# A change to a kernel

A Trainium2 kernel in raw Bass. Each change is traced through the code before it is run; then its result is given, and at the end why.

## The inputs

From the reference program:

~~~python
D_MODEL = 1024
BATCH = 1
SEQ = 128
DEPTH = 2
DEC_BATCH = 1
DEC_SEQ = 512
PAST_LEN = 128
GRID_W = 64
HEAD_DIM = 64
AXIS_DIM = HEAD_DIM // 2
GQA_HEADS = 8
GQA_KV_HEADS = 2
DIFF_HEADS = 4
FOURIER_GROUPS = 4
FOURIER_GROUP_DIM = 128
FOURIER_WIDTH = FOURIER_GROUPS * FOURIER_GROUP_DIM
GQA_WIDTH = GQA_HEADS * HEAD_DIM
GQA_KV_WIDTH = GQA_KV_HEADS * HEAD_DIM
DIFF_QK_WIDTH = DIFF_HEADS * 2 * HEAD_DIM
DIFF_V_WIDTH = DIFF_HEADS * 2 * HEAD_DIM
N_BRANCHES = 3
IN_WIDTH = (FOURIER_WIDTH + GQA_WIDTH + 2 * GQA_KV_WIDTH + 2 * DIFF_QK_WIDTH
            + DIFF_V_WIDTH + N_BRANCHES * D_MODEL)
N_EXPERTS = 16
N_EXPERT_GROUPS = 4
EXPERTS_PER_GROUP = N_EXPERTS // N_EXPERT_GROUPS
TOP_K = 2
D_EXPERT = 256
ROPE_THETA = 10000.0
Q_BLOCK = 128
EPS = 1e-6
kernel_name = 'hybrid_fourier_gqa_diffattn_moe_prefix_dit_step'
F32 = jnp.float32
~~~

The reference program's inputs, by name, type and shape:

~~~text
x_prompt: float32 [1, 128, 1024]
x_sample: float32 [1, 512, 1024]
cache_gqa_k: float32 [1, 2, 128, 2, 64]
cache_gqa_v: float32 [1, 2, 128, 2, 64]
cache_diff_k: float32 [1, 2, 128, 4, 2, 64]
cache_diff_v: float32 [1, 2, 128, 4, 128]
c: float32 [1, 1024]
c_ctx: float32 [1024]
norm1_g: float32 [2, 1024]
w_mod: float32 [2, 1024, 6144]
b_mod: float32 [2, 6144]
w_in: float32 [2, 1024, 5888]
gqa_q_norm: float32 [2, 64]
gqa_k_norm: float32 [2, 64]
diff_lambda: float32 [2, 4, 64]
diff_subln_g: float32 [2, 128]
w_fourier: float32 [2, 512, 1024]
w_gqa_o: float32 [2, 512, 1024]
w_diff_o: float32 [2, 512, 1024]
w_out: float32 [2, 1024, 1024]
norm2_g: float32 [2, 1024]
w_router: float32 [1024, 16]
router_bias: float32 [16]
w_e_gate: float32 [2, 16, 1024, 256]
w_e_up: float32 [2, 16, 1024, 256]
w_e_down: float32 [2, 16, 256, 1024]
final_norm_g: float32 [1024]
~~~

## The kernel

This version passes the check below. Parts that the changes do not touch are left out, as marked.

~~~python
from contextlib import ExitStack
import numpy as np
import concourse.bass as bass
from concourse import mybir
F32 = mybir.dt.float32
F32R = mybir.dt.float32r
ALU = mybir.AluOpType
ACT = mybir.ActivationFunctionType
AX = mybir.AxisListType
P = 128
D = 1024
KD = D // P
DEPTH = 2
N_PROMPT, N_SAMPLE, N_PAST = 128, 512, 128
TOK = N_PROMPT + N_SAMPLE
TT = TOK // P
HALF = TOK // 2
# ... lines 18 to 20 left out
FG, FGD = 4, 128
BW = 512
IN_COLS = 2816
WC = 256
NE, NG, EPG = 16, 4, 4
DE = 256
EPS = 1e-6
NH = 3
CH_QG, CH_KVG, CH_QD, CH_KD, CH_VD, CH_GATE = 2, 4, 5, 7, 9, 11
N_WIN = CH_GATE
N_STREAM = N_WIN + 12 + 4
SCALE = HD ** -0.5
# ... lines 33 to 37 left out
GROUP = 10
PAD = 2 * GROUP - 2
def build(nc, a, debug=None):
    names = set()
    with ExitStack() as ctx:
        ctx.enter_context(nc.allow_non_contiguous_dma(reason="small strided loads"))
        base = (nc.sbuf_base + 63) // 64 * 64
        def at(name, shape, off, dt=F32):
            assert name not in names and off % 32 == 0
            names.add(name)
            return nc.alloc_sbuf_tensor_at(name, shape, dt, offset=base + off)
        K = 1024
        x_T = at("x_T", [P, KD, TOK], 0)
        h_hi = at("h_hi", [P, KD, TOK], 20 * K, F32R)
        h_lo = at("h_lo", [P, KD, TOK], 40 * K, F32R)
        o = 60 * K
        ident = at("ident", [P, P], o)
        ones = at("ones", [P, P], o + 512)
        cond_T = at("cond_T", [P, KD, 2], o + 1024)
        mod_T = [at(f"mod_T{i}", [P, 48, 2], off) for i, off in enumerate((o + 1088, o + 3072))]
        gain_T = at("gain_T", [P, 16], o + 1472)
        mul1 = at("mul1", [P, KD, 2], o + 1536)
# ... lines 60 to 68 left out
        eps = at("eps", [P, 1], o + 1664)
# ... lines 70 to 72 left out
        Z = o + 3840
        Z = (Z + 63) // 64 * 64
        LIMIT = nc.sbuf_usable_end - base
        psum = ctx.enter_context(nc.psum_tensor("psum", [P, 8, 512], F32))
        def pair(n):
            return psum[:, 2 * (n % 4):2 * (n % 4) + 2, :]
# ... lines 79 to 81 left out
        def sem(name):
            s = ctx.enter_context(nc.semaphore(name))
            sems.append(s)
            return s
# ... lines 86 to 90 left out
        n_t, n_h, n_hi, n_lo = (sem(x) for x in ("norm_scaled", "norm_h", "norm_hi", "norm_lo"))
# ... lines 92 to 114 left out
        def modulate_act(act, h, mul, shift, kc):
            act.wait_ge(n_t, kc + 1)
            for s, (c0, c1) in enumerate(((0, N_PROMPT), (N_PROMPT, TOK))):
                act.activation(h[:, kc % NH, c0:c1], h[:, kc % NH, c0:c1], ACT.Identity,
                               bias=shift[:, kc, s:s + 1], scale=mul[:, kc, s:s + 1]).then_inc(n_h, 1)
        def modulate_dve(dve, h, rstd):
            for kc in range(KD + 1):
                if kc < KD:
                    if kc >= NH:
                        dve.wait_ge(n_lo, kc - NH + 1)
                    dve.tensor_tensor(h[:, kc % NH, :], x_T[:, kc, :], rstd[:, :], ALU.mult).then_inc(n_t, 1)
                if kc >= 1:
                    dve.wait_ge(n_h, 2 * kc)
                    dve.tensor_copy(h_hi[:, kc - 1, :], h[:, (kc - 1) % NH, :]).then_inc(n_hi, 1)
# ... lines 129 to 132 left out
        def mm_split(pe, out, st_hi, st_lo, mv_hi, mv_lo, start, stop):
            for n, (st, mv) in enumerate(((st_hi, mv_hi), (st_hi, mv_lo), (st_lo, mv_hi))):
                for q, dst in enumerate(out):
                    mm = pe.matmul(dst, st, mv[q], start=start and n == 0, stop=stop and n == 2)
            return mm
        def add_gated(dve, f, src, gate, done):
            parts = ((0, 0, 0, P), (1, 0, P, HALF), (1, 1, 0, HALF))
# ... lines 140 to 209 left out
        m_0, m_c, m_mm, m_ev, m_tr, m_cp, m_done, m_l, m_sg, s_row, s_lay = (sem(x) for x in (
            "cond_pad_cleared", "cond_pad_ready", "mod_product", "mod_evacuated", "mod_turned", "mod_kept", "mod_done", "lambda_step",
            "subln_gain", "gain_rows_loaded", "layer_small_loaded"))
        M = Z
        raw = [at(f"raw{i}", [P, KD, WC], M + 8 * K * i) for i in range(2)]
        whi = [at(f"whi{i}", [P, KD, WC], M + 16 * K + 8 * K * i, F32R) for i in range(2)]
        wlo = [at(f"wlo{i}", [P, KD, WC], M + 32 * K + 8 * K * i, F32R) for i in range(2)]
# ... lines 217 to 223 left out
        R = M + 63 * K
        assert R + 25 * K <= LIMIT, (R + 25 * K, LIMIT)
        u_T = at("u_T", [P, FG, TOK], M + 10 * K)
# ... lines 227 to 233 left out
        var_mix = at("var_mix", [P, TOK], R + 5 * K)
        rstd_mix = at("rstd_mix", [P, TOK], R + 7680)
        h_mix = at("h_mix", [P, NH, TOK], R)
# ... lines 237 to 268 left out
        s_full, s_free = sem("psum_full"), sem("psum_free")
# ... lines 270 to 341 left out
        before = at("before", [P, P], Z + 143 * K + 256)
# ... lines 343 to 378 left out
        assert 2560 + 320 * 17 + 2560 <= 10592 and 11008 + 4 * P <= 12 * K and Z + 144 * K <= LIMIT
        y_ab = [at(f"y_ab{t}", [P, 2, D], (20 + 8 * t) * K if t < 4 else Z + 104 * K) for t in range(TT)]
        sq_e = [at(f"sq_e{i}", [P, KD, P], Z + (112 + 4 * i) * K) for i in range(2)]
        nx_ld = [sem(f"w_in_next_loaded{i}") for i in range(2)]
        nx_hi, nx_lo = sem("w_in_next_hi"), sem("w_in_next_lo")
# ... lines 384 to 389 stand in the diff
        f_t, f_sc, f_e, f_last, f_g, f_s = (sem(x) for x in (
            "out_turned", "out_scaled", "out_gained", "out_last", "out_gain_loaded", "out_stored"))
        def keep_turned(act, f):
            act.wait_ge(k_t, f + 1)
            act.activation(h_tok[:, :, :].rearrange("p t (l c h) -> p t l c h", l=KD, c=KD)[:, :, :, f, :],
# ... lines 395 to 401 stand in the diff
        x_lo = {r: sem(f"expert_{r}_lo") for r in "gu"}
        h_ld = [sem(f"h_sel_loaded{i}") for i in range(2)]
        y_st = [sem(f"y_sel_stored{i}") for i in range(2)]
        y_ld = [sem(f"y_rows_loaded{i}") for i in range(TT)]
        r_c, r_x, r_q, r_lg, r_lk, r_lt, r_sd, r_sg, r_st, r_rk = (sem(x) for x in (
            "route_consts_loaded", "x_gained_ready", "x_squared", "route_sums", "route_sums_kept", "route_sums_turned",
            "norm2_std", "router_scores", "routing_step", "ranks_ready"))
        c_sw, c_pe, c_dg, c_sh, c_kp = (sem(x) for x in (
            "shift_router_step", "shift_logits_ready", "shift_diag_ready", "shift_row_ready", "shift_row_kept"))
        k_t, k_a, k_d, k_s, k_pk = (sem(x) for x in ("x_gained_turned", "x_gained_kept", "h_tok_ready", "h_rows_written",
                                                     "first_rows_marked"))
        x_th, x_hh, x_hl, x_gu, x_sg, x_gt, x_ac, x_ta, x_ak, x_dn, x_y0, x_y1 = (sem(x) for x in (
            "h_sel_turned", "h_T_hi", "h_T_lo", "gate_up_ready", "gate_sigmoid_x", "gate_gated", "act_ready", "act_turned",
            "act_T_kept", "down_ready", "y_sel_first_half", "y_sel_second_half"))
        m_za, m_zb, m_zt = (sem(x) for x in ("y_a_scaled", "y_summed", "y_turned"))
        x_step = sem("moe_residual")
# ... lines 418 to 431 left out
        for layer in range(DEPTH):
            first, last = layer == 0, layer == DEPTH - 1
# ... lines 434 to 437 left out
            shift1, gate1 = mods[:, 0:8, :], mods[:, 16:24, :]
            shift2, gate2 = mods[:, 24:32, :], mods[:, 40:48, :]
            with nc.Block() as block:
                @block.sync
                def _(sp):
# ... lines 443 to 446 left out
                    def stream(i):
# ... lines 448 to 451 left out
                        elif i < N_WIN + 12:
                            m, b = divmod(i - N_WIN, 3)
                            c0 = IN_COLS + b * D + m * WC
# ... lines 455 to 478 left out
                    sp.dma_start(k_cache[:, 2:6, :], a["cache_diff_k"][0, layer].rearrange("n h m d -> n h (m d)")).then_inc(s_kc, 16)
                    sp.dma_start(v_tok[:, 0, 0:P], a["cache_gqa_v"][0, layer].rearrange("n h d -> n (h d)")).then_inc(s_cv, 16)
                    sp.dma_start(v_tok[:, 0, P:640], a["cache_diff_v"][0, layer].rearrange("n h d -> n (h d)")).then_inc(s_cv, 16)
# ... lines 482 to 484 left out
                    sp.dma_start(a["new_gqa_k"][0, layer].rearrange("n h d -> n (h d)"), k_out_g[:, :]).then_inc(s_store, 16)
                    sp.wait_ge(s_free, unit_no[("z", CH_VD + 1, 0)] + 1)
                    sp.dma_start(a["new_diff_k"][0, layer].rearrange("n h m d -> n (h m d)"), k_out_d[:, :]).then_inc(s_store, 16)
                    sp.dma_start(a["new_gqa_v"][0, layer].rearrange("n h d -> n (h d)"), v_tok[:, 5, 0:P]).then_inc(s_store, 16)
                    sp.dma_start(a["new_diff_v"][0, layer].rearrange("n h d -> n (h d)"), v_tok[:, 5, P:640]).then_inc(s_store, 16)
                    def load_rest(k):
# ... lines 491 to 495 left out
                        else:
                            sp.wait_ge(s_full, unit_no[("z", N_WIN - 1, TT - 1)] + 1)
                        l, c0 = rest_columns(k)
# ... lines 499 to 505 left out
                    for n in range(12):
                        m, b = divmod(n, 3)
                        if n == 0:
                            sp.wait_ge(t_pv, NA)
                            sp.wait_ge(t_o, NA)
                            if first:
# ... lines 512 to 515 left out
                        if n == 0 and first:
# ... lines 517 to 521 left out
                    if first:
                        sp.wait_ge(s_rows0, 16)
                @block.gpsimd
                def _(pool):
                    if first:
                        pool.memset(wr[:, KD * NE:(KD + 1) * NE], 0.0)
                        pool.memset(eps[:, :], EPS)
                        pool.memset(cond_pad[:, :, :], 0.0).then_inc(m_0, 1)
                    def lo(i):
                        pool.wait_ge(w_hi, i + 1 - ahead)
                        pool.tensor_tensor(wlo[i % 2][:, :, :], raw[i % 2][:, :, :], whi[i % 2][:, :, :].bitcast(F32),
                                           ALU.subtract).then_inc(w_lo, 1)
# ... lines 534 to 540 stand in the diff
                    for m in range(4):
                        for b in range(3):
                            if N_WIN + 3 * m + b + 2 < N_STREAM:
                                lo(N_WIN + 3 * m + b + 2)
                        for fc in range(2):
                            pool.wait_ge(g_hi, 2 * m + fc + 1)
                            pool.tensor_tensor(mg_lo[:, 2 * m + fc, :], mg[:, fc, :], mg_hi[:, 2 * m + fc, :].bitcast(F32),
                                               ALU.subtract).then_inc(g_lo, 1)
# ... lines 549 to 551 left out
                def _(act):
                    def hi(i):
                        act.wait_ge(w_ld[i % 2], 16 * (i // 2 + 1 - ahead // 2))
                        act.activation(whi[i % 2][:, :, :], raw[i % 2][:, :, :], ACT.Copy).then_inc(w_hi, 1)
                    if first:
# ... lines 557 to 562 left out
                    def small_loads():
                        act.dma_start(qk_gain[:, 0, :], a["gqa_q_norm"][layer].partition_broadcast(P)).then_inc(s_lay, 16)
                        act.dma_start(qk_gain[:, 1, :], a["gqa_k_norm"][layer].partition_broadcast(P)).then_inc(s_lay, 16)
                        act.dma_start(sub_raw[:, :], a["diff_subln_g"][layer].rearrange("(p a) -> p a", a=1)).then_inc(s_lay, 16)
                        act.dma_start(lam_c[:, :], a["c_lambda"][layer].partition_broadcast(P)).then_inc(s_lay, 16)
                        act.dma_start(lam_in[:, :, :, :].rearrange("p a b d -> p (a b) d"),
                                      a["diff_lambda"][layer].partition_broadcast(P)).then_inc(s_lay, 16)
                    if first:
                        small_loads()
                    if first:
# ... lines 573 to 576 left out
                        root(act, n1, var_mix)
                        hi(0)
                        hi(1)
                        for j in range(MC):
                            act.wait_ge(m_mm, j + 1)
                            if j >= 2:
# ... lines 583 to 597 stand in the diff
                            act.activation(ab[:, u[1] % 2, :], flat(n)[:, 0:6 * P], ACT.Copy).then_inc(s_free, 1)
                            if u[1] in (1, 2):
                                hi(u[1] + 1)
                        elif u[0] == "y":
                            act.activation(y_T[:, u[1], 0:P], pair(n)[:, 0, 0:P], ACT.Copy)
                            act.activation(y_T[:, u[1], P:TOK], pair(n)[:, 1, :], ACT.Copy).then_inc(s_free, 1)
                        elif u[0] == "kcache":
                            act.activation(k_T[:, :, 0:P], flat(n)[:, 0:6 * P].rearrange("p (c k) -> p c k", c=6),
                                           ACT.Copy).then_inc(s_free, 1)
                        elif u[0] == "z":
# ... lines 608 to 612 left out
                            if c == CH_KVG:
                                act.activation(v_tok[:, key_tile(t), 0:P], flat(n)[:, P:2 * P], ACT.Copy)
                                act.activation(z_s[:, i % 4, 0:P], flat(n)[:, 0:P], ACT.Copy).then_inc(s_free, 1)
                            elif c >= CH_VD:
                                c0 = P + (c - CH_VD) * WC
                                act.activation(v_tok[:, key_tile(t), c0:c0 + WC], flat(n)[:, 0:WC], ACT.Copy).then_inc(s_free, 1)
                            else:
                                if c in (CH_KD, CH_KD + 1) and t == 0:
                                    c0 = (c - CH_KD) * WC
                                    act.activation(k_out_d[:, c0:c0 + WC], flat(n)[:, 0:WC], ACT.Copy)
                                act.activation(z_s[:, i % 4, :], flat(n)[:, 0:WC], ACT.Copy).then_inc(s_free, 1)
                            if c < CH_QD:
# ... lines 625 to 627 left out
                                act.wait_ge(s_free, n + 1)
                                act.activation(z_q[:, 0:w], z_s[:, i % 4, 0:w], ACT.Square).then_inc(s_vs, 1)
                                act.wait_ge(s_vs, 3 * n_sqrt + 3)
                                act.activation(z_d[:, 0:w // HD], z_v[:, 0:w // HD], ACT.Sqrt).then_inc(s_va, 1)
# ... lines 632 to 634 left out
                        else:
# ... lines 636 to 638 left out
                            if c in (CH_QG, CH_QG + 1, CH_QD, CH_QD + 1):
                                q0 = 2 * (c - CH_QG) if c < CH_QD else 4 + 2 * (c - CH_QD)
                                act.activation(q_T[:, q0:q0 + 2, t * P:(t + 1) * P], src, ACT.Copy,
                                               scale=SCALE).then_inc(s_free, 1)
                            else:
                                k0 = 0 if c == CH_KVG else 2 + 2 * (c - CH_KD)
                                act.activation(k_T[:, k0:k0 + 2, kt * P:(kt + 1) * P], src, ACT.Copy).then_inc(s_free, 1)
# ... lines 646 to 656 left out
                    def keep_T(i):
                        n, w = (2 if att[i][0] == "g" else 1), keys_of(i)
                        act.wait_ge(t_tr, i + 1)
                        if i == 0:
                            act.wait_ge(w_lo, N_WIN + (1 if first else 2) - ahead)
                        if i >= 2:
                            act.wait_ge(t_pv, i - 1)
                        act.activation(prob_T[i % 2][:, 0:n, :, :].rearrange("p m t q -> p m (t q)")[:, :, 0:w],
                                       turned_probs[:, 0:n, 0:w], ACT.Copy).then_inc(t_pt, 1)
# ... lines 666 to 678 left out
                    act.activation(od_r[:, :], od_ss[:, :], ACT.Sqrt).then_inc(d_2, 1)
                    if first:
                        hi(N_WIN + 1)
                    for m in range(4):
                        for b in range(3):
                            for fc in range(2):
# ... lines 685 to 688 left out
                                act.activation(sig_m[:, g % 2, :].rearrange("p (a b) -> p a b", a=2),
                                               pair(g % 2)[:, :, 0:HALF], ACT.Sigmoid).then_inc(g_sig, 1)
                            if (m, b) == (0, 0):
                                for h in range(DH):
                                    act.wait_ge(d_t, h + 1)
                                    act.wait_ge(m_sg, 1)
                                    act.activation(q_T[:, 4 + h, :], flat(h % 2)[:, 0:TOK], ACT.Copy,
                                                   scale=sub_gain[:, 0:1]).then_inc(d_k, 1)
                            if first and (m, b) == (0, 2):
                                act.dma_start(h_rows.rearrange("(t p) d -> p t d", p=P),
                                              a["c_zero"].unsqueeze(1).to_broadcast([P, N_TILES, D])).then_inc(s_rows0, 16)
                            if N_WIN + 3 * m + b + 2 < N_STREAM:
                                hi(N_WIN + 3 * m + b + 2)
                        for fc in range(2):
                            act.wait_ge(g_acc, 4 * (m + 1))
                            act.activation(mg_hi[:, 2 * m + fc, :], mg[:, fc, :], ACT.Copy).then_inc(g_hi, 1)
# ... lines 705 to 709 left out
                    for f in range(KD):
                        act.wait_ge(o_add, f + 1)
                        act.activation(xm[:, f, 0:P], x_T[:, f, 0:P], ACT.Copy, scale=mul2[:, f, 0:1])
                        act.activation(xm[:, f, P:TOK], x_T[:, f, P:TOK], ACT.Copy, scale=mul2[:, f, 1:2]).then_inc(r_x, 1)
                        if f % 2 == 1 and N_WIN + 14 + f // 2 < N_STREAM:
                            hi(N_WIN + 14 + f // 2)
                        if 1 <= f <= 4:
                            s, hf = divmod(f - 1, 2)
                            act.wait_ge(c_sh, f)
                            act.activation(shift_row[:, s, :].rearrange("p (l m) -> p l m", l=KD)[:, :, hf * 64:(hf + 1) * 64],
                                           psum[:, 7, :].rearrange("p (m l) -> p l m", l=KD), ACT.Copy).then_inc(c_kp, 1)
                    act.activation(junk[:, 0:1], eps[:, :], ACT.Sqrt)
                @block.vector
                def _(dve):
                    def scaled_gain(mul, col, g0):
                        return dve.scalar_tensor_tensor(
                            out=mul[:, :, :], in0=mods[:, col:col + 8, :], scalar=1.0,
                            in1=gain_T[:, g0:g0 + 8].unsqueeze(2).to_broadcast([P, KD, 2]), op0=ALU.add, op1=ALU.mult)
                    if first:
# ... lines 729 to 731 left out
                        rstd_of(dve, n1, var_mix, rstd_mix)
                        dve.wait_ge(m_tr, 1)
                        dve.tensor_copy(gain_T[:, :], psum[:, 4, 0:16]).then_inc(m_cp, 1)
                        dve.tensor_copy(gain_1[:, :], psum[:, 4, 64:80])
                        dve.tensor_copy(bias_T[:, :, :], psum[:, 4, 0:P].rearrange("p (l c) -> p l c", l=DEPTH)[:, :, 16:64]).then_inc(m_cp, 1)
                        dve.wait_ge(m_cp, 2)
                        dve.wait_ge(m_tr, MC)
# ... lines 739 to 748 stand in the diff
                    dve.tensor_reduce(lam_s[:, :], lam_pr[:, :, :], AX.X, ALU.add).then_inc(m_l, 1)
                    dve.tensor_scalar(sub_gain[:, :], sub_raw[:, :], lam_c[:, 1:2], None, ALU.mult).then_inc(m_sg, 1)
                    dve.wait_ge(m_l, 3)
                    dve.tensor_tensor(lam_d[:, :], lam_e[:, 1:2], lam_e[:, 0:1], ALU.subtract).then_inc(m_l, 1)
                    dve.wait_ge(m_l, 4)
                    dve.tensor_tensor(neg_lam[:, :], lam_d[:, :], lam_c[:, 0:1], ALU.subtract).then_inc(m_l, 1)
# ... lines 755 to 758 left out
                    for g in range(FG):
                        dve.wait_ge(s_free, unit_no[("u", g)] + 1)
                        u_s = u_T[:, g, P:TOK]
                        dve.tensor_tensor(fold[:, 0, g, 1:2 * P], u_s[:, 1:2 * P], u_s[:, 4 * P - 1:2 * P:-1], ALU.add)
                        dve.tensor_tensor(fold[:, 1, g, 1:2 * P], u_s[:, 1:2 * P], u_s[:, 4 * P - 1:2 * P:-1], ALU.subtract)
# ... lines 764 to 772 left out
                    for i, (c, t) in enumerate(turned):
# ... lines 774 to 778 left out
                        dve.wait_ge(s_free, zn + 1)
                        if i >= 1:
                            dve.wait_ge(s_rope, i)
                        if i >= 4:
                            dve.wait_ge(s_full, unit_no[("x",) + turned[i - 4]] + 1)
                        if is_gqa(c):
                            dve.wait_ge(s_vs, 3 * n_sqrt + 1)
                            dve.tensor_reduce(z_ss[:, 0:nh], z_q[:, 0:w].rearrange("p (h d) -> p h d", d=HD),
                                              AX.X, ALU.add).then_inc(s_vs, 1)
                            dve.wait_ge(s_vs, 3 * n_sqrt + 2)
                            dve.tensor_scalar(z_v[:, 0:nh], z_ss[:, 0:nh], 1.0 / HD, EPS, ALU.mult, ALU.add).then_inc(s_vs, 1)
# ... lines 790 to 820 left out
                        else:
                            dve.tensor_tensor(outs[0], outs[0], tv, ALU.add).then_inc(s_rope, 1)
# ... lines 823 to 844 left out
                    def keep_mods(k0):
                        src = psum[:, 7, 256:256 + 4 * GROUP].rearrange("p (q u s) -> p u q s", q=2, s=2)
                        for u0, u1 in group_parts(k0):
                            l, c0 = rest_columns(k0 + u0)
                            c1 = c0 // P + 2 * (u1 - u0)
# ... lines 850 to 879 left out
                    if first:
                        dve.wait_ge(m2_cp, 1)
                        dve.tensor_copy(gain_T[:, :], gain_1[:, :]).then_inc(m2_cp, 1)
# ... lines 883 to 885 left out
                    dve.tensor_scalar(od_ss[:, :], od_ss[:, :], 1.0 / (2 * HD), EPS, ALU.mult, ALU.add).then_inc(d_1, 1)
                    dve.wait_ge(d_2, 1)
                    dve.reciprocal(od_ss[:, :], od_r[:, :]).then_inc(d_1, 1)
# ... lines 889 to 894 left out
                    for m in range(4):
                        for b in range(3):
                            for fc in range(2):
# ... lines 898 to 911 left out
                                if b > 0:
                                    dve.wait_ge(g_pfree, g + 1)
                                    dve.tensor_tensor(mg[:, fc, :], mg[:, fc, :], mg_t[:, :], ALU.add).then_inc(g_acc, 1)
# ... lines 915 to 921 left out
                    dve.tensor_reduce(swr[:, :, :], sw[:, :, :, :], AX.X, ALU.add).then_inc(c_sw, 1)
                    for f in range(KD):
# ... lines 924 to 928 left out
                        dve.tensor_tensor(sq2[:, f % 2, :], x_T[:, f, :], x_T[:, f, :], ALU.mult).then_inc(r_q, 1)
                        if f == 0:
                            dve.memset(top2[:, TT * NE:(TT + 1) * NE], 0.0)
                        if f == KD - 2:
                            dve.wait_ge(c_pe, 1)
                            dve.tensor_copy(crow[:, 0, :], psum[:, 7, 0:NE])
                            dve.tensor_copy(crow[:, 1:TT, :], psum[:, 7, NE:2 * NE].unsqueeze(1).to_broadcast([P, TT - 1, NE])).then_inc(c_sw, 1)
                @block.tensor
                def _(pe):
# ... lines 938 to 944 left out
                    if first:
# ... lines 946 to 949 left out
                        pe.transpose(psum[:, 4, 0:P], row_in[:, :], ident[:, :])
                        pe.wait_ge(m_c, 1)
                        for j in range(MC):
# ... lines 953 to 955 left out
                            for kc in range(KD):
                                q = kc % 4
                                mm = pe.matmul(psum[32 * q:32 * q + 32, j % 2, :], cond_pad[:, kc, PAD:PAD + 32], wm[j][:, kc, :],
                                               start=(kc < 4), stop=(kc >= 4))
                            mm.then_inc(m_mm, 1)
# ... lines 961 to 967 stand in the diff
                                pe.wait_ge(waits, kc + 1)
                            cs = slice(fc * P, (fc + 1) * P)
                            mm = mm_split(pe, [dst[:, 0, 0:HALF], dst[:, 1, 0:HALF]],
                                          whi[i % 2][:, kc, cs], wlo[i % 2][:, kc, cs],
                                          [mv_hi[:, kc, 0:HALF], mv_hi[:, kc, HALF:TOK]],
                                          [mv_lo[:, kc, 0:HALF], mv_lo[:, kc, HALF:TOK]], kc == 0, kc == KD - 1)
# ... lines 974 to 980 stand in the diff
                            mm = mm_split(pe, [pair(g)[:, 0, 0:HALF], pair(g)[:, 1, 0:HALF]],
                                          whi[g // 2][:, kc, cs], wlo[g // 2][:, kc, cs],
                                          [h_hi[:, kc, 0:HALF], h_hi[:, kc, HALF:TOK]],
# ... lines 984 to 989 stand in the diff
                        if u[0] == "u":
                            continue
                        elif u[0] == "ab":
                            g = u[1]
                            if g == 0:
                                pe.wait_ge(s_small, 16 * 4)
                            pe.wait_ge(s_fd, g + 2)
                            pe.matmul(flat(n)[:, 0:2 * P], u_T[:, g, 0:P], dft_ch[:, :], start=True, stop=True)
# ... lines 998 to 1003 left out
                            pe.matmul(flat(n)[:, 4 * P:5 * P], u_mid[:, g, :], dft_ch[:, 0:P],
                                      start=False, stop=True).then_inc(s_full, 1)
                        elif u[0] == "y":
                            g = u[1]
                            pe.wait_ge(s_free, unit_no[("ab", g)] + 1)
                            for part in range(2):
                                pe.matmul(pair(n)[:, 0, 0:P], ab[:, g % 2, part * P:(part + 1) * P], dft_pr[:, part, :],
                                          start=(part == 0), stop=(part == 1))
                            for part in range(2):
                                for j in range(2):
                                    k = 2 + 2 * part + j
                                    mm = pe.matmul(pair(n)[:, 1, :], ab[:, g % 2, k * P:(k + 1) * P], dft_tab[:, part, j, :],
                                                   start=(k == 2), stop=(k == 5))
                            mm.then_inc(s_full, 1)
                        elif u[0] == "kcache":
# ... lines 1019 to 1021 left out
                            mm.then_inc(s_full, 1)
                        elif u[0] == "z":
# ... lines 1024 to 1029 left out
                            mm.then_inc(s_full, 1)
                        else:
# ... lines 1032 to 1036 left out
                            mm.then_inc(s_full, 1)
# ... lines 1038 to 1058 left out
                    def turn_rest():
                        for q in range(2):
                            c0 = 256 + 2 * GROUP * q
# ... lines 1062 to 1140 left out
                    def route_sums(f):
                        pe.wait_ge(r_x, f + 1)
                        pe.wait_ge(r_q, f + 1)
                        for q in range(4):
                            c0, w = ((0, 3 * P), (3 * P, 2 * P))[q // 2]
# ... lines 1146 to 1271 left out
                def _(act):
                    def hi(i, r):
# ... lines 1274 to 1277 left out
                        act.activation(gu_hi[i % 2][:, n, :, :], gu_raw[i % 2][:, n, :, :], ACT.Copy).then_inc(x_hi[r], 1)
                    def h_high(i):
# ... lines 1280 to 1282 left out
                        act.activation(hT_hi[i % 2][:, :, :].rearrange("p k s -> p (k s)"), flat(1)[:, :],
                                       ACT.Copy).then_inc(x_hh, 1)
# ... lines 1285 to 1289 left out
                    def keep_y(i):
# ... lines 1291 to 1293 left out
                        act.activation(y_sel[i % 2][:, 0:512], psum[:, 5, :], ACT.Copy).then_inc(x_y0, 1)
                    def keep_act(i):
# ... lines 1296 to 1298 left out
                        act.activation(aT[i % 2][:, :, :].rearrange("p j s -> p (j s)"), psum[:, 4, 0:2 * P],
                                       ACT.Copy).then_inc(x_ak, 1)
# ... lines 1301 to 1303 left out
                    act.activation(std_t[:, 3:TT], turned_sums[:, 0:2, 96], ACT.Sqrt, bias=eps[:, :], scale=1.0 / D).then_inc(r_sd, 1)
# ... lines 1305 to 1329 left out
                    if not last:
                        act.wait_ge(x_lo["u"], N_TILES - 1)
                        for c in range(2):
                            act.wait_ge(nx_ld[c], 16)
                            act.activation(whi[c][:, :, :], raw[c][:, :, :], ACT.Copy).then_inc(nx_hi, 1)
                    def scale_a(t):
                        act.wait_ge(y_ld[t], 32)
                        act.activation(y_ab[t][:, 0, :], y_ab[t][:, 0, :], ACT.Copy, scale=w_ab[:, 0, t:t + 1]).then_inc(m_za, 1)
# ... lines 1338 to 1352 stand in the diff
                                scale_a(s + 1)
                            if 2 <= s < TT + 2:
                                t = s - 2
                                act.wait_ge(f_t, t + 1)
                                if t >= 1:
                                    act.wait_ge(e_sq, t)
                                act.activation(sq_f[:, :], flat(2 + t % 2)[:, :], ACT.Square, accum_out=f_ss[:, t:t + 1]).then_inc(e_sq, 1)
                            if 3 <= s < TT + 2:
                                t = s - 3
                                act.wait_ge(e_rstd, t + 1)
                                act.activation(y_tok[:, t, :], flat(2 + t % 2)[:, :], ACT.Copy, scale=f_rs[:, t:t + 1]).then_inc(f_sc, 1)
                            if 2 <= s < TT + 2:
                                t = s - 2
                                act.wait_ge(e_var, t + 1)
                                act.activation(f_sd[:, t:t + 1], f_v[:, t:t + 1], ACT.Sqrt).then_inc(e_std, 1)
                @block.vector
                def _(dve):
# ... lines 1370 to 1377 left out
                    def ranks(dst, v, n):
                        jj = v.unsqueeze(3).to_broadcast([P, n, 4, 4])
                        ii = v.unsqueeze(2).to_broadcast([P, n, 4, 4])
# ... lines 1381 to 1386 left out
                    def finish_rows(t):
                        s = int(t > 0)
                        dve.scalar_tensor_tensor(out=h_tok[:, t, :], in0=h_tok[:, t, :], scalar=rs2[:, t:t + 1], in1=shift_row[:, s, :],
                                                 op0=ALU.mult, op1=ALU.add).then_inc(k_d, 1)
# ... lines 1391 to 1467 left out
                    def lo(i, r):
# ... lines 1469 to 1472 left out
                        dve.tensor_tensor(gu_lo[i % 2][:, n, :, :], gu_raw[i % 2][:, n, :, :],
                                          gu_hi[i % 2][:, n, :, :].bitcast(F32), ALU.subtract).then_inc(x_lo[r], 1)
                    def h_low(i):
                        dve.wait_ge(x_hh, i + 1)
                        dve.tensor_tensor(hT_lo[i % 2][:, :, :].rearrange("p k s -> p (k s)"), flat(1)[:, :],
                                          hT_hi[i % 2][:, :, :].rearrange("p k s -> p (k s)").bitcast(F32),
                                          ALU.subtract).then_inc(x_hl, 1)
# ... lines 1480 to 1511 left out
                    if not last:
                        dve.wait_ge(x_gu, N_TILES)
                        for c in range(2):
                            dve.wait_ge(nx_hi, c + 1)
                            dve.tensor_tensor(wlo[c][:, :, :], raw[c][:, :, :], whi[c][:, :, :].bitcast(F32),
                                              ALU.subtract).then_inc(nx_lo, 1)
                    for t in range(TT + 4):
                        if t < TT:
                            dve.wait_ge(m_za, t + 1)
                            dve.scalar_tensor_tensor(out=y_ab[t][:, 0, :], in0=y_ab[t][:, 1, :], scalar=w_ab[:, 1, t:t + 1],
                                                     in1=y_ab[t][:, 0, :], op0=ALU.mult, op1=ALU.add).then_inc(m_zb, 1)
                        if last and 3 <= t < TT + 3:
                            dve.wait_ge(e_std, t - 2)
                            dve.reciprocal(f_rs[:, t - 3:t - 2], f_sd[:, t - 3:t - 2]).then_inc(e_rstd, 1)
                        if 1 <= t < TT + 1:
                            dve.wait_ge(m_zt, t)
                            s, cols = int(t > 1), slice((t - 1) * P, t * P)
                            for f in range(KD):
                                ins = dve.scalar_tensor_tensor(
# ... lines 1531 to 1536 stand in the diff
                    if last:
                        dve.wait_ge(f_g, 16)
                        dve.wait_ge(e_rstd, TT)
# ... lines 1540 to 1550 stand in the diff
                        if f >= 2:
                            pe.wait_ge(k_a, f - 1)
                        for t in range(TT):
                            mm = pe.transpose(flat(2 - 2 * (f % 2))[:, t * P:(t + 1) * P], xm[:, f, t * P:(t + 1) * P], ident[:, :])
                        mm.then_inc(k_t, 1)
                    turn_gained(0)
                    pe.wait_ge(r_lk, 1)
                    for j in range(2):
                        pe.transpose(psum[:, 3, j * P:(j + 1) * P], sums[:, j * P:(j + 1) * P], ident[:, :])
                    pe.transpose(psum[:, 3, 2 * P:2 * P + 64], sums[0:64, 2 * P:3 * P], ident[0:64, 0:64]).then_inc(r_lt, 1)
# ... lines 1561 to 1565 left out
                    for m in range(1, TT + 1):
                        mm = pe.matmul(psum[:, 2, m * NE:(TT + 1) * NE], ones[:, :], top2[:, 0:(TT + 1 - m) * NE],
# ... lines 1568 to 1571 left out
                    def turn_h(i):
                        pe.wait_ge(h_ld[i % 2], 16 * ((i + 1) // 2))
                        pe.wait_ge(x_hl, i)
                        for kc in range(KD):
                            mm = pe.transpose(flat(1)[:, kc * P:(kc + 1) * P], h_sel[i % 2][:, kc * P:(kc + 1) * P], ident[:, :])
# ... lines 1577 to 1592 left out
                    def down(i):
                        pe.wait_ge(x_ak, i + 1)
                        pe.wait_ge(d_ld[i % 3], 16 * (i // 3 + 1))
                        for hf in range(2):
                            if i >= 1:
                                pe.wait_ge(x_y1 if hf else x_y0, i)
                            cs = slice(hf * 512, (hf + 1) * 512)
# ... lines 1600 to 1603 left out
                    def turn_act(i):
# ... lines 1605 to 1607 left out
                        for j in range(2):
                            mm = pe.transpose(psum[:, 4, j * P:(j + 1) * P], act_x[i % 2][:, j * P:(j + 1) * P], ident[:, :])
# ... lines 1610 to 1627 left out
                        if i >= 1:
                            down(i - 1)
                    turn_act(N_TILES - 1)
                    down(N_TILES - 1)
                    pe.wait_ge(x_y0, N_TILES)
                    pe.wait_ge(x_y1, N_TILES)
# ... lines 1634 to 1640 stand in the diff
                        if t >= 2:
                            pe.wait_ge(f_sc, t - 1)
                        for f in range(KD):
                            mm = pe.transpose(flat(2 + t % 2)[:, f * P:(f + 1) * P], x_T[:, f, t * P:(t + 1) * P], ident[:, :])
                        mm.then_inc(f_t, 1)
                    for t in range(TT):
                        pe.wait_ge(m_zb, t + 1)
                        if t >= 2:
                            pe.wait_ge(x_step, t - 1)
                        for f in range(KD):
                            mm = pe.transpose(flat(t % 2)[:, f * P:(f + 1) * P], y_ab[t][:, 0, f * P:(f + 1) * P], ident[:, :])
                        mm.then_inc(m_zt, 1)
                        if t >= 1:
                            if last:
                                turn_x(t - 1)
                            else:
                                sum_tile(t - 1)
# ... lines 1658 to 1664 stand in the diff
    c = {"c_ident": np.eye(P, dtype=f), "c_ones": np.ones((P, P), f)}
    j = np.arange(4)
    c["c_row_sum"] = np.array([[float(p % 32 == s) for s in range(2 * GROUP)] for p in range(P)], f)
    c["c_tie"] = np.where(j[None, :] < j[:, None], f(0), np.finfo(f).tiny).astype(f)
    init = [0.8 - 0.6 * np.exp(-0.3 * l) for l in range(DEPTH)]
# ... lines 1670 to 1672 left out
    c["c_zero"] = np.zeros((P, D), f)
    c["c_iota"] = np.arange(1, P + 1).astype(f)
    c["c_before"] = np.triu(np.ones((P, P), f), 1)
# ... lines 1676 to 1719 left out
~~~

## The check

Each version is built for the chip and then run in the instruction-level simulator with its race detector on. The run must end, and the outputs must be finite and agree with the reference within bounds. A version can fail by a data race, a semaphore race, a deadlock, NaN or inf, wrong values, a read of memory that it has not written, or a refusal by the build. The simulator fills memory that was never written with NaN and refuses most reads of bytes that still belong to an earlier tile. The race detector takes semaphore waits and drains, with what follows from them, as order. Queue order serves between TensorE's matmuls and transposes, except in the row-tile case below; on another engine it does not order a compute instruction's write after an earlier compute instruction's read, whatever the distance. It also counts as data races, when nothing orders them, two engines on one PSUM bank and 32-partition quadrant, reads included; two matmuls from different row tiles of one tiling mode into one bank and quadrant; and two Pool instructions in which different Q7 cores both read or both write the same 16 partitions, the cores being counted from each operand's start partition. A wait on an engine's compute instruction covers its earlier compute instructions. Most reads of SBUF or PSUM bytes last written under another tensor's name are refused, padding included.

## Change 1, to the kernel above

~~~diff
--- before.py
+++ after.py
@@ -384,6 +384,11 @@
         e_sq, e_sum, e_var, e_std, e_rstd = (sem(x) for x in (
             "residual_squared", "squares_summed", "residual_var", "residual_std", "residual_rstd"))
         y_tok = at("y_tok", [P, TT, D], Z)
+        TA = 3
+        parts = ((0, TA * P), (TA * P, TOK))
+        n_a, n_b, n_u = sem("norm_first_part"), sem("norm_second_part"), sem("u_first_part_ready")
+        e_diag = at("rstd_diag_e", [P, TT, P], 56 * K)
+        e_sd, e_rs = (at(f"residual_{x}_tok", [P, TT], Z + 126 * K + 128 + 32 * i) for i, x in enumerate(("std", "rstd")))
         fin_bc = at("fin_bc", [P, D], 56 * K)
         sq_f = at("sq_f", [P, D], Z + 112 * K)
         f_ss, f_v, f_sd, f_rs = (at(f"final_{x}", [P, TT], Z + 126 * K + 32 * i) for i, x in enumerate(("ss", "var", "std", "rstd")))
@@ -395,7 +400,29 @@
                            flat(2 - 2 * (f % 2))[:, 0:TOK].rearrange("p (t h l) -> p t l h", t=TT, l=KD), ACT.Copy).then_inc(k_a, 1)
         turned_sums = psum[:, 3, 0:3 * P].rearrange("p (j c) -> p j c", c=P)
         def stat(t):
-            return psum[:, 5, 0:P] if t == 0 else psum[:, 6, (t - 1) * P:t * P]
+            return psum[:, 6, t:t + 1] if t < TA else psum[:, 7, t:t + 1]
+        def squares_act(act, t):
+            act.wait_ge(x_step, t + 1)
+            act.activation(sq_e[t % 2][:, :, :], x_T[:, :, t * P:(t + 1) * P], ACT.Square).then_inc(e_sq, 1)
+        def std_act(act, part, done):
+            t0, t1 = parts[part][0] // P, parts[part][1] // P
+            act.activation(e_sd[:, t0:t1], psum[:, 6 + part, t0:t1], ACT.Sqrt, bias=eps[:, :], scale=1.0 / D).then_inc(done, 1)
+        def spread_dve(dve, part, done, n0):
+            t0, t1 = parts[part][0] // P, parts[part][1] // P
+            dve.wait_ge(done, n0 + 1)
+            dve.reciprocal(e_rs[:, t0:t1], e_sd[:, t0:t1]).then_inc(done, 1)
+            dve.wait_ge(done, n0 + 2)
+            dve.tensor_tensor(e_diag[:, t0:t1, :], ident[:, :].unsqueeze(1).to_broadcast([P, t1 - t0, P]),
+                              e_rs[:, t0:t1].unsqueeze(2).to_broadcast([P, t1 - t0, P]), ALU.mult).then_inc(done, 1)
+        def spread_pe(pe, part, done, n0):
+            t0, t1 = parts[part][0] // P, parts[part][1] // P
+            pe.wait_ge(done, n0 + 3)
+            pe.matmul(psum[:, 4 + part, 0:(t1 - t0) * P], ones[:, :], e_diag[:, t0:t1, :].rearrange("p t c -> p (t c)"),
+                      start=True, stop=True).then_inc(done, 1)
+        def spread_act(act, part, done, n0):
+            c0, c1 = parts[part]
+            act.wait_ge(done, n0 + 4)
+            act.activation(rstd_mix[:, c0:c1], psum[:, 4 + part, 0:c1 - c0], ACT.Copy).then_inc(done, 1)
         gu_ld = [sem(f"expert_gate_up_loaded{i}") for i in range(2)]
         d_ld = [sem(f"expert_down_loaded{i}") for i in range(3)]
         x_hi = {r: sem(f"expert_{r}_hi") for r in "gu"}
@@ -534,7 +561,7 @@
                     if first:
                         lo(0)
                         lo(1)
-                    for kc in range(KD):
+                    for kc in range(KD if first else 0):
                         modulate_pool(pool, h_mix, kc)
                     for i in range(2, N_WIN + 2):
                         lo(i)
@@ -583,15 +610,36 @@
                                 act.wait_ge(m_tr, j - 1)
                             act.activation(mod_rows[:, j % 2, :], psum[:, j % 2, :], ACT.Copy).then_inc(m_ev, 1)
                     for kc in range(KD):
-                        modulate_act(act, h_mix, mul1, shift1, kc)
+                        if first:
+                            modulate_act(act, h_mix, mul1, shift1, kc)
+                    def parts_act():
+                        act.activation(sq_e[(TT - 1) % 2][:, :, :], x_T[:, :, (TT - 1) * P:TOK], ACT.Square).then_inc(e_sq, 1)
+                        for p in range(2):
+                            for kc in range(KD):
+                                if p == 0 and kc == 2:
+                                    act.wait_ge(e_sum, 1)
+                                    std_act(act, 1, n_b)
+                                if p == 0 and kc == 6:
+                                    spread_act(act, 1, n_b, 0)
+                                act.wait_ge(n_t, KD * p + kc + 1)
+                                for s, (c0, c1) in enumerate(((0, P), (P, TA * P)) if p == 0 else ((0, 0), parts[1])):
+                                    if c1 > c0:
+                                        act.activation(h_mix[:, kc % NH, c0:c1], h_mix[:, kc % NH, c0:c1], ACT.Identity,
+                                                       bias=shift1[:, kc, s:s + 1], scale=mul1[:, kc, s:s + 1]).then_inc(n_h, 1)
+                        for g in range(FG):
+                            act.wait_ge(n_u, g + 1)
+                            act.activation(u_T[:, g, 0:TA * P], pair(g)[:, 0, 0:TA * P], ACT.Copy)
                     if not first:
+                        parts_act()
                         small_loads()
                     act.wait_ge(m_l, 2)
                     act.activation(lam_e[:, :], lam_s[:, :], ACT.Exp).then_inc(m_l, 1)
                     n_sqrt = 0
                     for n, u in enumerate(units):
                         act.wait_ge(s_full, n + 1)
-                        if u[0] == "u":
+                        if u[0] == "u" and not first:
+                            act.activation(u_T[:, u[1], TA * P:TOK], pair(n)[:, 1, 0:TOK - TA * P], ACT.Copy).then_inc(s_free, 1)
+                        elif u[0] == "u":
                             act.activation(u_T[:, u[1], :].rearrange("p (a b) -> p a b", a=2), pair(n)[:, :, 0:HALF],
                                            ACT.Copy).then_inc(s_free, 1)
                         elif u[0] == "ab":
@@ -739,10 +787,31 @@
                         dve.tensor_tensor(mods[:, 0:MB2, :], psum[:, 5, 0:2 * MB2].rearrange("p (c s) -> p c s", s=2),
                                           bias_T[:, 0, 0:MB2].unsqueeze(2).to_broadcast([P, MB2, 2]), ALU.add).then_inc(m_cp, 1)
                         dve.wait_ge(m_cp, 3)
-                    scaled_gain(mul1, 8, 0).then_inc(m_done, 1)
+                    pass
                     if first:
                         dve.wait_ge(n1[4], 1)
-                    modulate_dve(dve, h_mix, rstd_mix)
+                    def part_dve(p):
+                        c0, c1 = parts[p]
+                        for kc in range(KD + 1):
+                            if kc < KD:
+                                if kc >= NH:
+                                    dve.wait_ge(n_lo, KD * p + kc - NH + 1)
+                                dve.tensor_tensor(h_mix[:, kc % NH, c0:c1], x_T[:, kc, c0:c1], rstd_mix[:, c0:c1], ALU.mult).then_inc(n_t, 1)
+                            if kc >= 1:
+                                s = KD * p + kc
+                                dve.wait_ge(n_h, 2 * kc if p == 0 else 2 * KD + kc)
+                                dve.tensor_copy(h_hi[:, kc - 1, c0:c1], h_mix[:, (kc - 1) % NH, c0:c1]).then_inc(n_hi, 1)
+                                dve.wait_ge(n_hi, s)
+                                dve.tensor_tensor(h_lo[:, kc - 1, c0:c1], h_mix[:, (kc - 1) % NH, c0:c1],
+                                                  h_hi[:, kc - 1, c0:c1].bitcast(F32), ALU.subtract).then_inc(n_lo, 1)
+                            if p == 0 and kc == 3:
+                                spread_dve(dve, 1, n_b, 0)
+                    if first:
+                        modulate_dve(dve, h_mix, rstd_mix)
+                    else:
+                        part_dve(0)
+                        dve.wait_ge(n_b, 5)
+                        part_dve(1)
                     dve.wait_ge(s_lay, 16 * 5)
                     dve.tensor_tensor(lam_pr[:, :, :], lam_in[:, :, 0, :], lam_in[:, :, 1, :], ALU.mult).then_inc(m_l, 1)
                     dve.wait_ge(m_l, 1)
@@ -961,7 +1030,8 @@
                             if j >= 1:
                                 turn_mod(j - 1)
                         turn_mod(MC - 1)
-                    pe.wait_ge(m_done, 1)
+                    if first:
+                        pe.wait_ge(m_done, 1)
                     def feature_major(dst, i, fc, mv_hi, mv_lo, waits=None):
                         for kc in range(KD):
                             if waits is not None:
@@ -974,7 +1044,7 @@
                         return mm
                     if first:
                         pe.wait_ge(w_lo, 2)
-                    for kc in range(KD):
+                    for kc in range(KD if first else 0):
                         pe.wait_ge(n_lo, kc + 1)
                         for g in range(FG):
                             cs = slice(g % 2 * P, (g % 2 + 1) * P)
@@ -984,6 +1054,26 @@
                                           [h_lo[:, kc, 0:HALF], h_lo[:, kc, HALF:TOK]], kc == 0, kc == KD - 1)
                             if kc == KD - 1:
                                 mm.then_inc(s_full, 1)
+                    def project_part(p):
+                        c0, c1 = parts[p]
+                        for kc in range(KD):
+                            pe.wait_ge(n_lo, KD * p + kc + 1)
+                            if p == 0 and kc == 3:
+                                spread_pe(pe, 1, n_b, 0)
+                            for g in range(FG):
+                                cs = slice(g % 2 * P, (g % 2 + 1) * P)
+                                mm = mm_split(pe, [pair(g)[:, p, 0:c1 - c0]], whi[g // 2][:, kc, cs], wlo[g // 2][:, kc, cs],
+                                              [h_hi[:, kc, c0:c1]], [h_lo[:, kc, c0:c1]], kc == 0, kc == KD - 1)
+                                if kc == KD - 1:
+                                    mm.then_inc(s_full if p else n_u, 1)
+                    if not first:
+                        for f in range(KD):
+                            if f == 0:
+                                pe.wait_ge(e_sq, 1)
+                            mm = pe.matmul(stat(TT - 1), sq_e[(TT - 1) % 2][:, f, :], ones[:, 0:1], start=(f == 0), stop=(f == KD - 1))
+                        mm.then_inc(e_sum, 1)
+                        project_part(0)
+                        project_part(1)
                     for n, u in enumerate(units):
                         if n >= 4:
                             pe.wait_ge(s_free, n - 3)
@@ -1338,15 +1428,16 @@
                     scale_a(0)
                     if not last:
                         scale_a(1)
-                        for t in range(TT):
+                        for t in range(TT - 1):
                             if t + 2 < TT:
                                 scale_a(t + 2)
-                            act.wait_ge(x_step, t + 1)
                             if t >= 2:
                                 act.wait_ge(e_sum, t - 1)
-                            act.activation(sq_e[t % 2][:, :, :], x_T[:, :, t * P:(t + 1) * P], ACT.Square).then_inc(e_sq, 1)
-                        act.wait_ge(e_var, 2)
-                        act.activation(var_mix[:, :], var_mix[:, :], ACT.Sqrt).then_inc(e_std, 1)
+                            squares_act(act, t)
+                            if t == TA - 1:
+                                act.wait_ge(e_sum, TA)
+                                std_act(act, 0, n_a)
+                        spread_act(act, 0, n_a, 0)
                     else:
                         for s in range(TT + 3):
                             if s + 1 < TT:
@@ -1531,6 +1622,8 @@
                                     out=x_T[:, f, cols], in0=flat((t - 1) % 2)[:, f * P:(f + 1) * P], scalar=gate2[:, f, s:s + 1],
                                     in1=x_T[:, f, cols], op0=ALU.mult, op1=ALU.add)
                             ins.then_inc(x_step, 1)
+                            if not last and t == TA + 1:
+                                spread_dve(dve, 0, n_a, 0)
                         if last and 2 <= t < TT + 2:
                             dve.wait_ge(e_sq, t - 1)
                             dve.tensor_scalar(f_v[:, t - 2:t - 1], f_ss[:, t - 2:t - 1], 1.0 / D, EPS, ALU.mult, ALU.add).then_inc(e_var, 1)
@@ -1540,11 +1633,10 @@
                         dve.scalar_tensor_tensor(out=y_tok[:, TT - 1, :], in0=flat(2 + (TT - 1) % 2)[:, :], scalar=f_rs[:, TT - 1:TT],
                                                  in1=fin_bc[:, :], op0=ALU.mult, op1=ALU.mult).then_inc(f_last, 1)
                     else:
-                        dve.wait_ge(e_sum, TT)
-                        dve.tensor_scalar(var_mix[:, 0:P], psum[:, 5, 0:P], 1.0 / D, EPS, ALU.mult, ALU.add).then_inc(e_var, 1)
-                        dve.tensor_scalar(var_mix[:, P:TOK], psum[:, 6, :], 1.0 / D, EPS, ALU.mult, ALU.add).then_inc(e_var, 1)
-                        dve.wait_ge(e_std, 1)
-                        dve.reciprocal(rstd_mix[:, :], var_mix[:, :]).then_inc(e_rstd, 1)
+                        nxt = mod_T[layer + 1]
+                        dve.scalar_tensor_tensor(
+                            out=mul1[:, :, :], in0=nxt[:, 8:16, :], scalar=1.0,
+                            in1=gain_T[:, 0:8].unsqueeze(2).to_broadcast([P, KD, 2]), op0=ALU.add, op1=ALU.mult)
                 @block.tensor
                 def _(pe):
                     def turn_gained(f):
@@ -1634,7 +1726,7 @@
                     def sum_tile(t):
                         pe.wait_ge(e_sq, t + 1)
                         for f in range(KD):
-                            mm = pe.matmul(stat(t), ones[:, :], sq_e[t % 2][:, f, :], start=(f == 0), stop=(f == KD - 1))
+                            mm = pe.matmul(stat(t), sq_e[t % 2][:, f, :], ones[:, 0:1], start=(f == 0), stop=(f == KD - 1))
                         mm.then_inc(e_sum, 1)
                     def turn_x(t):
                         pe.wait_ge(x_step, t + 1)
@@ -1658,7 +1750,7 @@
                     if last:
                         turn_x(TT - 1)
                     else:
-                        sum_tile(TT - 1)
+                        spread_pe(pe, 0, n_a, 0)
             clear()
 def constants():
     f = np.float32
~~~

### Trace

1. The diff, in order.
 - Setup: `TA = 3`, `parts = ((0,384),(384,640))`, semaphores `n_a, n_b, n_u`, and new SBUF tensors `e_diag` (56K, 2560 B), `e_sd` and `e_rs` (Z+126K+128, +160).
 - Helpers: `stat(t)` becomes one column, bank 6 for t<3 and bank 7 for t=3,4. `squares_act`, `std_act` and the `spread_*` functions are new; spread products go to bank 4 (part 0) or 5 (part 1).
 - Pool: `modulate_pool` runs only if `first`.
 - ACT, attention block: `modulate_act` only if `first`, `parts_act` otherwise; "u" evacuation of `u_T` is split for layer 1.
 - DVE, attention block: `scaled_gain(mul1, 8, 0).then_inc(m_done, 1)` becomes `pass`; `part_dve` is added for layer 1.
 - PE, attention block: the `m_done` wait only if `first`; `project_part` uses banks 0,2,4,6 and then 1,3,5,7.
 - MoE ACT: four tiles are squared, with `std_act` on part 0 after the third of them, then `spread_act` on part 0.
 - MoE DVE: `spread_dve` at t=4; the var/rstd tail is replaced by writing `mul1` for the next layer.
 - MoE PE: `sum_tile` operands swapped; `spread_pe` replaces the last `sum_tile`.

2. New statistic shape. `pe.matmul(stat(t), sq_e[t % 2][:, f, :], ones[:, 0:1], ...)` has a stationary operand of 128x128 and a moving one of 128x1, so the output is [128 tokens, 1]. Each of the eight f adds 128 features. Does `start` on stat(1) harm stat(0) in bank 6? The Trainium skill's PSUM page says `first_mm` clears the bits of the bank and not its data, and stat(0) is already complete. Closed.

3. MoE tail, `n_a`. ACT at t=2 waits `e_sum` 1, squares tile 2 after `x_step` 3, waits `e_sum` 3, then increments `n_a` to 1. PE reaches `sum_tile(2)` in its t=3 trip, needing `m_zb` 4, which needs `m_za` 4; `scale_a(3)` was issued at ACT t=1. DVE at t=4 finishes tile 3 (`x_step` 4), waits `n_a` 1, then raises it to 2 and 3. PE in its t=4 trip turns tile 4 and runs `sum_tile(3)` with `e_sq` 4 from ACT t=3, then `spread_pe` waits 3 and raises 4. `spread_act` waits 4 and raises 5. The chain ends, with no cycle. Part 0's product is 384 fp32, 1536 bytes, which fits bank 4.

4. Bank conflict in that tail? `std_act` reads bank 6 after `e_sum` 3; the next statistic, stat(3), goes to bank 7. Turned tiles use `flat(t % 2)`. Bank 4 was last read by `keep_act`, and `down` waits `x_ak`. The gate/up product's bank is in left-out lines, so bank 7 cannot be completely checked.

5. Layer 1, `n_b`. ACT squares tile 4 and PE waits `e_sq` 1, writes `psum[:, 7, 4:5]`, and raises `e_sum` to 1. At kc=2 ACT waits that, reads `psum[:, 7, 3:5]` (column 3 kept from MoE), and raises `n_b` to 1. DVE at kc=3 waits 1 and raises it to 3. PE at kc=3 waits `n_lo` 4, which DVE produces in its kc=4 trip after `spread_dve`; that needs `n_h` 8 from ACT kc=3, before ACT's kc=6 wait. `spread_pe` raises 4, ACT at kc=6 raises 5, and DVE waits 5 before part 1. There is no cycle.

6. Does part 0's projection collide with these banks? It writes banks 0, 2, 4 and 6, while ACT reads 7 and 5. Part 1 writes 1, 3, 5 and 7 only after `n_lo` 9, which lies behind `dve.wait_ge(n_b, 5)`. Ordered.

7. Does `e_diag` at 56K = 57344 meet `h_lo` (40960 to 61440)? Part 1's diagonals occupy 58880 to 59904, the first bytes of `h_lo[:, 7, :]`. DVE writes that row at kc=8 after `n_h` 16, which ACT raises at kc=7, past its kc=6 wait on `n_b` 4. PE's read is therefore complete. Closed.

8. `n_h` counts: part 0 adds two per kc, 16 in all; part 1 adds one, because range (0,0) is skipped. The wait `2 * KD + kc` gives 17 for kc=1 and 24 for kc=8. It agrees.

9. `mul1` in layer 1. The MoE tail writes it from `mod_T[layer + 1]` on DVE, with the block's end between that and ACT's read. The shape [P,8,2] matches. `m_done` is neither raised nor waited in layer 1. Consistent.

10. `mul1` in layer 0. Who writes it? Before the change the only printed writer was `scaled_gain(mul1, 8, 0).then_inc(m_done, 1)`, run in both layers. The diff replaces it by an unconditional `pass`, not by a call under `if first`. The new writer stands at the end of layer 0's MoE block, after every layer-0 use. Could left-out lines 729 to 731 write it? They precede the copies that make `gain_T` and `mods`, the inputs of that formula, and the span from those copies to the `pass` is printed up to lines the diff itself shows. No printed line fills `mul1` before its first read.

11. First reader: in layer 0 ACT still runs `modulate_act(act, h_mix, mul1, shift1, kc)`. It waits `n_t` 1, which DVE raises in `modulate_dve` at kc=0, a path that no longer contains the write. The activation then takes `scale=mul1[:, 0, 0:1]`, bytes at o+1536 never written under that name, hence NaN fill in the simulator. Nothing blocks ACT from arriving: the modulation products need only `m_mm` and `m_tr`, and PE does those before its own stop.

12. Second consequence: PE in layer 0 executes `pe.wait_ge(m_done, 1)` under `if first`. The increment left with the same line. Without PE, `s_full` never rises, ACT stops at its first unit and DVE at `s_free`. An increment hidden later on DVE would stand behind that `s_free` wait and could not free PE. So a hang follows even if the unwritten scale were tolerated.

13. Order of the two. PE stalls silently at `m_done`, and a stall is reported only once nothing else can move. Meanwhile DVE issues kc=0 and ACT reads `mul1`. The read comes first. Its kind is a read of memory never written; the NaN is its symptom, and any NaN in `h_mix` comes after it.

14. Weighing. The MoE statistics, the spread chains and the `e_diag` overlap close on the printed lines. The fault is the deleted layer-0 computation of `mul1`, certain on every schedule. The forecast is a refused or NaN read of `mul1` in layer 0, ranked above the deadlock on `m_done`, which would show if that read were let through.

Verdict before the run: it reads memory that it has not written, or goes out of bounds (chance of passing: 3 in 100).

### Result

The version read memory that it had not written, or went out of bounds.

~~~text
RuntimeError: Attempt to read data for sbuf tensor mul1_58 (id: 15) accessed memory that's uninitialized
~~~

## Trying a fix

Steps 10 and 11 name this fault: `mul1_58` in the message is `mul1`, whose layer-0 writer the change replaced by `pass`. Restoring `scaled_gain(mul1, 8, 0)` under `first` supplies both the scale and the `m_done` increment of step 12; layer 1 keeps the moved write.

~~~diff
--- before.py
+++ after.py
@@ -788,6 +788,6 @@
                                           bias_T[:, 0, 0:MB2].unsqueeze(2).to_broadcast([P, MB2, 2]), ALU.add).then_inc(m_cp, 1)
                         dve.wait_ge(m_cp, 3)
-                    pass
                     if first:
+                        scaled_gain(mul1, 8, 0).then_inc(m_done, 1)
                         dve.wait_ge(n1[4], 1)
                     def part_dve(p):
~~~

In layer 0 the vector engine again writes `mul1` before the `n_t` increment that releases the reader, and raises `m_done` for the tensor engine. The remaining risk lies in layer 1, which no run has reached: `sq_e` or `e_diag` may share bytes with a left-out tensor, and `e_sq`, raised in its attention block, is counted again in its MoE block unless it is cleared between. Passing is more likely than not. Chance of passing: 70 in 100.

The patched version failed with a data race.

~~~text
RaceCondition: Single-core race (core 0)
WRITE(final_ss_215) without proper synchronization with prior op READ(final_ss_215) which is DVE instruction #1706, but this WRITE is only synchronized with DVE instructions through #1696.
Prior Instruction I-18979 : DVE TensorScalarPtr wait:S[residual_squared]>=1 out=[dt.float32@final_var_216_set:[[5, 128], [1, 1]]] in=[dt.float32@final_ss_215_set:[[5, 128], [1, 1]], 0.0009765625, 0.000001] op0=AluOpType.mult reverse0=False op1=AluOpType.add reverse1=False apply_transpose=False is_tensor_scalar_addr=False is_scalar_tensor_tensor=False is_tensor_tensor_scan=False negate_second_output=False  update:S[residual_var]++1
[cut]
~~~

### A second try, on top of the first

The first fault is gone: `mul1` is filled, and a second fault that it hid now shows. In layer 1 the change's `parts_act` raises `e_sq`, named `residual_squared`, once in the attention block. The printed `clear()` stands after the MoE block, so the count evidently carries over. There DVE reaches `dve.wait_ge(e_sq, t - 1)` at t=2; the message shows it as `residual_squared>=1`. The old increment satisfies it, and instruction #1706 reads `f_ss`, printed as `final_ss_215`, before ACT's `accum_out` write of it. That write is ordered only after DVE #1696. The listing is cut after the reader. The attention square needs a counter that the last MoE block does not wait on; `n_a` has no printed use in layer 1, so no later count has to be shifted.

~~~diff
--- before.py
+++ after.py
@@ -614,5 +614,5 @@
                             modulate_act(act, h_mix, mul1, shift1, kc)
                     def parts_act():
-                        act.activation(sq_e[(TT - 1) % 2][:, :, :], x_T[:, :, (TT - 1) * P:TOK], ACT.Square).then_inc(e_sq, 1)
+                        act.activation(sq_e[(TT - 1) % 2][:, :, :], x_T[:, :, (TT - 1) * P:TOK], ACT.Square).then_inc(n_a, 1)
                         for p in range(2):
                             for kc in range(KD):
@@ -1070,5 +1070,5 @@
                         for f in range(KD):
                             if f == 0:
-                                pe.wait_ge(e_sq, 1)
+                                pe.wait_ge(n_a, 1)
                             mm = pe.matmul(stat(TT - 1), sq_e[(TT - 1) % 2][:, f, :], ones[:, 0:1], start=(f == 0), stop=(f == KD - 1))
                         mm.then_inc(e_sum, 1)
~~~

With `e_sq` untouched in layer 1's attention block, the last MoE block again counts one increment per tile, so `f_ss` is read after its write. `n_a` ends layer 0 at 5 and must be zero when layer 1 starts, which `clear()` likely does for every semaphore made by `sem`. `e_sum` also carries one increment over, but no printed line of the last MoE block waits on it. A remaining fault in the final output is possible, though less likely. Chance of passing: 86 in 100.

The patched version passed the check.

The pass confirms both repairs together: the `mul1` write with its `m_done` increment, and `n_a` in place of `e_sq`; the patched version was not run on a chip. The patch cures both faults and gives up no part of the change, though `n_a` now serves two purposes. That `clear()` empties `n_a` between layers was a guess at left-out lines, which the pass supports. The extra `e_sum` increment stays; no printed later line waits on it.

## Why change 1 failed

The check and the message give the first rule: memory must be written before it is read. Before the change, `scaled_gain(mul1, 8, 0)` ran in both layers ahead of the `n_t` increment, and a wait on an engine's compute instruction covers its earlier compute instructions.

The second rule is that a wait for at least a count cannot tell whose increment it counts. Before the change the attention block did not raise `e_sq`, so each count in the last MoE block stood for one tile squared there. The extra increment came before the wait and before the increments that the wait was meant to count, so it stood in for one of them; ordered after either, it would have done no harm. A borrowed semaphore with later waits therefore has to be cleared first, or those counts shifted, unless something else orders what the waits guard.

A chip would be harmed too (not run): by the code, ACT would scale by whatever SBUF held, and PE would stop at `pe.wait_ge(m_done, 1)`, unless a left-out line raises it. With only that mended, DVE could read a column of `f_ss` before ACT's sum lands, and the final norm would be wrong.

The trace in hindsight. The forecast was right about the first failure. Step 10 decided it, by noticing that the deleted call had served both layers while its replacement serves only layer 1. Step 11 named the likely reader and step 13 the order, read before stall. Recounted: the `n_h` waits of step 8, the diagonals of step 7 and the `n_b` chain of step 5 hold. Step 4 left bank 7 open over left-out lines, so step 14 went too far in saying that the MoE statistics close on the printed lines. Step 12 guessed that no left-out increment of `m_done` precedes the `s_free` wait. The hang was not reached, and the patched version does not have it.

The trace missed a second fault. Step 5 followed `e_sq` and `e_sum` through layer 1's attention block but not into the last layer's MoE waits. The second run shows that the `e_sq` increment survives into that block, so step 14's single fault was one too few.

To carry over. When a change moves a computation to the end of the previous loop iteration, check that the first iteration still has a writer for the buffer and an increment for each wait that the removed line served. When it raises an existing semaphore in a new block, follow that count to every later wait before the next clear.
